# A change to a kernel

A Trainium2 kernel in raw Bass. Each change is traced through the code before it is run; then its result is given, and at the end why.

## The inputs

From the reference program:

~~~python
D_MODEL = 1024
BATCH = 1
SEQ = 1024
DEPTH = 2
DEC_BATCH = 1
DEC_SEQ = 32
PAST_LEN = 256
CHUNK = 64
QBLOCK = 128
HEAD_DIM = 64
N_RET = 6
N_FOX = 6
N_DIFF = 6
DIFF_QK = HEAD_DIM // 2
RET_W = N_RET * HEAD_DIM
FOX_W = N_FOX * HEAD_DIM
DIFF_W = N_DIFF * HEAD_DIM
MIX_W = RET_W + FOX_W + DIFF_W
IN_W = 4 * RET_W + 3 * FOX_W + N_FOX + 3 * DIFF_W
D_FF = 4 * D_MODEL
ROPE_THETA = 10000.0
EPS = 1e-6
FORGET_BIAS = 3.0
kernel_name = 'hybrid_streaming_encoder_step'
_drawn_inputs = setup_inputs
def setup_inputs(seed: int = 0) -> dict:
    key = jax.random.key(seed)
    ks = jax.random.split(key, 32)
    f32 = jnp.float32
    def nrm(k, shape, scale):
        return jax.random.normal(k, shape, f32) * scale
    return {
        'x_prompt': nrm(ks[0], (BATCH, SEQ, D_MODEL), 1.0),
        'x_sample': nrm(ks[1], (DEC_BATCH, DEC_SEQ, D_MODEL), 1.0),
        'cache_fox_k': nrm(ks[2], (DEPTH, DEC_BATCH, PAST_LEN, N_FOX, HEAD_DIM), 1.0),
        'cache_fox_v': nrm(ks[3], (DEPTH, DEC_BATCH, PAST_LEN, N_FOX, HEAD_DIM), 1.0),
        'cache_fox_logf': jax.nn.log_sigmoid(nrm(ks[4], (DEPTH, DEC_BATCH, PAST_LEN, N_FOX), 1.0) + FORGET_BIAS),
        'cache_diff_k': nrm(ks[5], (DEPTH, DEC_BATCH, PAST_LEN, N_DIFF, HEAD_DIM), 1.0),
        'cache_diff_v': nrm(ks[6], (DEPTH, DEC_BATCH, PAST_LEN, N_DIFF, HEAD_DIM), 1.0),
        'state_ret': nrm(ks[7], (DEPTH, DEC_BATCH, N_RET, HEAD_DIM, HEAD_DIM), 0.5),
        'c_prompt': nrm(ks[8], (BATCH, D_MODEL), 1.0),
        'c_sample': nrm(ks[9], (DEC_BATCH, D_MODEL), 1.0),
        'norm1_g': 1.0 + nrm(ks[10], (DEPTH, D_MODEL), 0.05),
        'norm2_g': 1.0 + nrm(ks[11], (DEPTH, D_MODEL), 0.05),
        'w_ada': nrm(ks[12], (DEPTH, D_MODEL, 6 * D_MODEL), D_MODEL ** -0.5),
        'b_ada': nrm(ks[13], (DEPTH, 6 * D_MODEL), 0.02),
        'w_in': nrm(ks[14], (DEPTH, D_MODEL, IN_W), D_MODEL ** -0.5),
        'b_forget': FORGET_BIAS + nrm(ks[15], (DEPTH, N_FOX), 0.1),
        'ret_norm_g': 1.0 + nrm(ks[16], (DEPTH, RET_W), 0.05),
        'ret_norm_b': nrm(ks[17], (DEPTH, RET_W), 0.02),
        'lam_q1': nrm(ks[18], (DEPTH, DIFF_QK), 0.1),
        'lam_k1': nrm(ks[19], (DEPTH, DIFF_QK), 0.1),
        'lam_q2': nrm(ks[20], (DEPTH, DIFF_QK), 0.1),
        'lam_k2': nrm(ks[21], (DEPTH, DIFF_QK), 0.1),
        'diff_norm_g': 1.0 + nrm(ks[22], (DEPTH, DIFF_W), 0.05),
        'w_out': nrm(ks[23], (DEPTH, MIX_W, D_MODEL), MIX_W ** -0.5),
        'w_up': nrm(ks[24], (DEPTH, D_MODEL, D_FF), D_MODEL ** -0.5),
        'w_down': nrm(ks[25], (DEPTH, D_FF, D_MODEL), D_FF ** -0.5),
        'final_g': 1.0 + nrm(ks[26], (D_MODEL,), 0.05),
    }
def setup_inputs(seed=0):
    import zlib
    import numpy as np
    out = dict(_drawn_inputs(seed))
    spreads = {}
    factors = {'cache_fox_logf': 12.008,
     'ret_norm_g': 3.54,
     'ret_norm_b': 8.0,
     'lam_q1': 3.147,
     'lam_q2': 2.898,
     'lam_k2': 5.83,
     'diff_norm_g': 2.706}
    for name, (base, spread) in spreads.items():
        noise = np.random.default_rng([zlib.crc32(name.encode()), seed]).standard_normal(out[name].shape)
        drawn = base * np.exp(spread * noise) if base else spread * noise
        out[name] = __import__('jax').numpy.asarray(drawn.astype(out[name].dtype))
    for name, factor in factors.items():
        out[name] = (out[name] * factor).astype(out[name].dtype)
    return out
~~~

## The kernel

This version passes the check below. Parts that the changes do not touch are left out, as marked.

~~~python
import numpy as np
import concourse.bass as bass
import concourse.mybir as mybir
D, FF, L = 1024, 4096, 2
TP, TS, PAST, CHUNK = 1024, 32, 256, 64
T = TP + TS
KB = D // 128
HD, PAIRS = 64, 3
GW = 352
GROUPS = T // GW
QT = 9
NKEY = T + PAST
# ... lines 13 to 19 left out
OUT1_BASE = 38
# ... lines 21 to 47 left out
PRODUCTS = key_products()
NP = len(PRODUCTS)
# ... lines 50 to 54 left out
DIFFS, FOXES = 12, 6
COMPS = DIFFS + FOXES
SLOTS = COMPS * NP
def component(u):
    return (2, u // 4, u % 4) if u < DIFFS else (1, (u - DIFFS) // 2, (u - DIFFS) % 2)
# ... lines 60 to 62 left out
def first_of(p):
    return 4 * p if p < 3 else DIFFS + 2 * (p - 3)
def last_of(p):
    return 4 * p + 3 if p < 3 else DIFFS + 2 * (p - 3) + 1
# ... lines 67 to 75 left out
ROW_LEAD, TURN_LAG = 8, 2
def ring_table():
    at = []
    for u in range(COMPS):
        for r in range(NR):
            at.append((NP * (u - 1) + r - ROW_LEAD, 0, "row", u, r))
        at.append((NP * (u - 1) + NR - 1 - ROW_LEAD + TURN_LAG, 1, "turn", u, 0))
    for j in range(3):
        for g in range(GROUPS):
            at.append((NP * (4 * j + 4) + 12, 2, "mean", j, g))
    for i in range(24):
        at.append((NP * DIFFS + 23 + i, 3, "out", i, 0))
    return sorted(at)
RING = ring_table()
NRING = len(RING)
FIRST_SLOT = RING[0][0]
# ... lines 92 to 97 stand in the diff
def loads_after(u):
    return {0: [6], 1: [7], 2: [8], 3: [9], 4: [10], 5: [11], 7: [12], 9: [13], 11: [14], 12: [15], 13: [16],
            14: [17]}.get(u, [])
STACK_DMAS = {2: 7, 1: 9}
def stacked(u):
    return sum(16 * STACK_DMAS[component(v)[0]] for v in range(u % 6, u + 1, 6))
STACKED = [stacked(12 + z) for z in range(6)]
P_ITEMS = 54
SLOT_OF = ([2, 0, 1, 1] * PAIRS + [0, 1, 0, 1] + [0, 1, 2, 3, 0, 1, 2, 0, 3] * 2 + [1, 2, 0, 1] + [2, 0, 1, 2])
class Chain:
    def __init__(self, eng, sem):
        self.eng, self.sem, self.k = eng, sem, 0
    def mark(self, ins):
        ins.then_inc(self.sem, 1)
        self.k += 1
        return self.k
    def link(self, ins):
        self.eng.wait_ge(self.sem, self.mark(ins))
# ... lines 116 to 123 left out
def build(nc, I, O):
# ... lines 125 to 169 left out
    vec = sb("vec", [128, L, 3, 3])
# ... lines 171 to 185 left out
    mix_hi, e = at("mix_hi", [128, PAIRS * T], F32R, region_a)
    mix_lo, region_b = at("mix_lo", [128, PAIRS * T], F32R, e)
# ... lines 188 to 240 left out
    za = [None, None]
    za[0], e = at("za0", [128, T], F32, e)
    za[1], e = at("za1", [128, T], F32, e)
    zb, e = at("zb", [128, T], F32, e)
    z_sq, e = at("z_sq", [128, T], F32, e)
# ... lines 246 to 254 left out
    def S(name):
        return nc.alloc_semaphore(name)
    passed, const_in, x_in, layer_in, act_self, dve_self, pool_hi = S("passed"), S("const_in"), S("x_in"), S("layer_in"), S("act_self"), S("dve_self"), S("pool_hi")
    pool_self = S("pool_self")
    act_done, dve_done = S("act_done"), S("dve_done")
    ada_in = [S(f"ada_in{i}") for i in range(ADA_SLOTS)]
    raw_in = [S("raw_in0"), S("raw_in1")]
    raw_used, w_ready, w_used = S("raw_used"), S("w_ready"), S("w_used")
    cond_exp, cond_ready = S("cond_exp"), S("cond_ready")
    ada_done, ada_part, mod_ps, mod_kept = S("ada_done"), S("ada_part"), S("mod_ps"), S("mod_kept")
    lam_dot, lam_exp = S("lam_dot"), S("lam_exp")
    sq_ready, sq_ready_dve, sq_used, rb_ready, tn_ready, hi_ready, lo_ready = [
        S(n) for n in ("sq_ready", "sq_ready_dve", "sq_used", "rb_ready", "tn_ready", "hi_ready", "lo_ready")]
    up_ps, up_relu, up_hi, up_lo, down_ps, down_kept, sq_kept = [
        S(n) for n in ("up_ps", "up_relu", "up_hi", "up_lo", "down_ps", "down_kept", "sq_kept")]
    out_ps, out_kept = S("out_ps"), S("out_kept")
    y_ready, y_out = S("y_ready"), S("y_out")
    f_ps, f_kept, f_sums, f_split, f_ln, f_z, f_log, f_turned, f_tok, f_cum, f_rows, f_wsplit, f_in, f_cache, f_out = [
        S(n) for n in ("f_ps", "f_kept", "f_sums", "f_split", "f_ln", "f_z", "f_log", "f_turned", "f_tok", "f_cum", "f_rows", "f_wsplit", "f_in",
                       "f_cache", "f_out")]
    M = [{n: S(f"ret_{n}") for n in (
        "proj", "qk_kept", "v_kept", "turned", "qkT_kept", "o_ps", "o_kept", "stat", "rstd", "normed", "mix_turned",
        "mix_hi_kept", "mix_lo_kept", "u_ps", "state_kept", "s_ps", "s_kept", "gate_ps", "gate_exp", "gate_kept", "y_pre",
        "y_gated", "decay_in", "state_in", "state_out")}]
    rows_in, rope_in, p_ps, p_kept, rot_in, rot_c, qk32, qk_hi, qk_lo, ck_in = [
        S(n) for n in ("rows_in", "rope_in", "p_ps", "p_kept", "rot_in", "rot_c", "qk32", "qk_hi", "qk_lo", "ck_in")]
    q_out, k_out = [S(f"q_out{p}") for p in range(6)], [S(f"k_out{p}") for p in range(6)]
    v_out = [S("v_out0"), S("v_out1")]
    stk_in = [S(f"stk_in{z}") for z in range(6)]
# ... lines 284 to 290 stand in the diff
    LAYER = [[(ada_bias[:, li], "b_ada"), (norm_g[:, li], "norm_g"), (vec[:, li], "vec"), (bias_f[:, li:li + 1], "b_forget"),
              (lam_v[:, li], "lam"), (lam_c[:, li], "c_lam")] for li in range(L)]
    def settle(e):
        e.sem_inc(passed, 1)
    def from_layer(name, li):
        src = I[name][ds(li, 1)]
        dims = "abcdef"[:len(src.shape) - 1]
        return src.rearrange(f"o {' '.join(dims)} -> (o {dims[0]}) {' '.join(dims[1:])}")
    def pair_ap(a, n):
        src = a[ds(n, 1)]
        dims = "abcdef"[:len(src.shape) - 1]
        return src.rearrange(f"o {' '.join(dims)} -> (o {dims[0]}) {' '.join(dims[1:])}")
    def begin(e, li, p):
        e.wait_ge(act_done, li * PHASES + (p + PRIME))
        e.wait_ge(dve_done, li * PHASES + (p + PRIME))
    PASSES = [(w_hi, 0), (w_lo, 0), (w_hi, 1)]
    def unit_passes(slot):
# ... lines 308 to 310 left out
    with nc.Block() as block:
        @block.sync
        def _(sp):
# ... lines 314 to 325 left out
            def stack_load(li, u):
# ... lines 327 to 340 left out
                else:
                    f, r = 2 * ((u - DIFFS) % 3), slice(64 * a, 64 * a + 64)
# ... lines 343 to 361 left out
            def row_load(li, u):
                m = component(u)[0]
                q = qb_[u % 6] if m == 2 else qb_[2 * ((u - DIFFS) % 3) + 1]
                r0 = 96 if m == 2 else 66
                sp.wait_ge(r_used, li * NRING + RING_INDEX["turn", u, 0] + 1)
# ... lines 367 to 369 left out
            def attend(li):
# ... lines 371 to 384 left out
                for u in range(COMPS):
                    if u + 1 < COMPS:
                        row_load(li, u + 1)
                    for w in loads_after(u):
                        sp.wait_ge(st, li * SLOTS + (u + 1) * NP)
# ... lines 390 to 392 left out
                        if w == DIFFS:
                            sp.wait_ge(f_rows, (li + 1) * 32)
                        stack_load(li, w)
                    for p in range(2, 6):
                        if u == last_of(p - 2) + 1:
                            sp.wait_ge(pv, li * SLOTS + u * NP)
# ... lines 399 to 403 left out
            for li in range(L):
                for u in range(OUT1_BASE + 1):
# ... lines 406 to 417 left out
        def _(pool):
            pool.sem_inc(raw_used, PRIME - 1)
            def split(li, u, uc, slot, width, used):
                pool.wait_ge(raw_in[uc % 2], (li * (NU // 2) + (u - uc % 2) // 2 + 1 if isinstance(u, int) else u) * 16)
                pool.wait_ge(w_used, used)
                settle(pool)
                hi, lo = (w3_hi[:], w3_lo[:]) if slot == 3 else (w_hi[:, slot, 0:width], w_lo[:, slot, 0:width])
                pool.tensor_copy(hi, raw[:, uc % 2, 0:width]).then_inc(pool_hi, 1)
                pool.wait_ge(pool_hi, 1)
                pool.sem_clear(pool_hi)
                pool.tensor_tensor(lo, raw[:, uc % 2, 0:width], hi.bitcast(F32), ALU.subtract).then_inc(w_ready, 1)
                pool.wait_ge(w_ready, li * NU + u + 1 if isinstance(u, int) else used_after[0])
                pool.sem_inc(raw_used, 1)
            def values_framed(li):
                pool.wait_ge(p_ps, (li + 1) * P_ITEMS)
                pool.memset(vb[0][:, :, 1, :], 1.0).then_inc(ones_set, 1)
# ... lines 434 to 461 stand in the diff
                w = ada_w[:, u % ADA_SLOTS, :]
                if u:
                    pool.wait_ge(ada_done, g * (2 * KB) + (2 * u + 2 * ADA_SLOTS))
                for q in range(2):
                    settle(pool)
                    last = pool.tensor_scalar(ada_acc[:, 1 if u else 0, q, :], w, cond[:, u, q:q + 1], None, ALU.mult)
                    last.then_inc(ada_part if u else ada_done, 1)
                for q in range(2 if u else 0):
                    pool.wait_ge(ada_part, ((li - 1) * ADA_CHUNKS + f) * (2 * KB - 2) + (2 * (u - 1) + q + 1))
                    settle(pool)
                    pool.tensor_tensor(ada_acc[:, 0, q, :], ada_acc[:, 0, q, :], ada_acc[:, 1, q, :],
                                       ALU.add).then_inc(ada_done, 1)
            used_after = [None]
            pool_own = Chain(pool, pool_self)
            link = pool_own.link
            for li in range(L):
                for u, slot in enumerate(SLOT_OF):
                    before = [v for v in range(u) if SLOT_OF[v] == slot]
                    last = before[-1] + 1 if before else 16 if slot == 3 else 0
                    if u == OUT2_BASE + 3:
# ... lines 482 to 490 stand in the diff
                with pool.Fori(0, MLP_CHUNKS) as f:
                    for u in range(8):
                        used_after[0] = f * 8 + (li * NU + MLP_BASE + u + 1)
                        split(li, f * 4 + (li * (NU // 2) + MLP_BASE // 2 + u // 2 + 1), u % 2, u % 2, UNIT,
                              f * 8 + (li * NU + MLP_BASE + u))
                        if li + 1 < L:
                            if u == 0:
                                pool.wait_ge(mod_ps, f + (li + 1) * ADA_CHUNKS)
                            ada_unit(li + 1, f, u)
        @block.tensor
        def _(pe):
            mm = nc.tensor.matmul
            turn = nc.tensor.transpose
            pe.sem_inc(w_used, 1)
            pe.sem_inc(sq_used, SQS)
            pe.wait_ge(const_in, 16 * len(CONSTS))
# ... lines 507 to 526 left out
            def pairs(li):
                s = M[0]
                settle(pe)
                with pe.Fori(0, PAIRS) as j:
# ... lines 531 to 545 left out
                    for t in range(QT):
# ... lines 547 to 552 left out
                        for k in range(KB):
                            for w, low in PASSES:
                                last = mm(ps[0:r, 6 + t % 2, 0:384], (h_lo if low else h_hi)[:, k * T + 128 * t:k * T + 128 * t + r],
                                          w[:, :, k * 128:(k + 1) * 128],
                                          start=(k == 0 and w is w_hi and not low), stop=(k == KB - 1 and low == 1))
# ... lines 558 to 574 left out
            def retention(s, n, ub):
# ... lines 576 to 585 left out
                for g in range(GROUPS):
                    for k in range(KB):
                        for w, low in PASSES:
                            last = mm(ps[:, GATE_BANK[g], 0:GW], w[:, 1, k * 128:(k + 1) * 128],
                                      (h_lo if low else h_hi)[:, k * T + g * GW:k * T + (g + 1) * GW],
                                      start=(k == 0 and w is w_hi and not low), stop=(k == KB - 1 and low == 1))
# ... lines 592 to 626 left out
            def out_tile(m, i, w_of, dst, k_groups):
                b, g = divmod(i, 3)
                for k in k_groups:
                    for y, (w, low) in enumerate(w_of):
                        last = mm(dst, w[:, k * 256 + b % 2 * 128:k * 256 + b % 2 * 128 + 128],
                                  (mix_lo if low else mix_hi)[:, k * T + g * GW:k * T + (g + 1) * GW],
                                  start=(k == 0 and y == 0), stop=(k == 2 and y == 2))
                return last
            def out_proj(m, li):
                begin(pe, li, OUT1 if m else OUT0)
                c, u0 = li * 2 + m, OUT1_BASE if m else RET_OUT
                if m:
                    pe.wait_ge(mixed, li * 6 + 6)
# ... lines 640 to 649 left out
            def forget_sums(li):
                pe.wait_ge(f_wsplit, li + 1)
                for g in range(GROUPS):
                    if g == 2:
                        pe.wait_ge(f_kept, li * 3 + 1)
                    for k in range(KB):
                        for w, low in ((wf_hi, 0), (wf_lo, 0), (wf_hi, 1)):
                            last = mm(ps[:, 6 + g % 2, 0:GW], w[:, 6 * k:6 * k + 128],
                                      (h_lo if low else h_hi)[:, k * T + g * GW:k * T + (g + 1) * GW],
                                      start=(k == 0 and w is wf_hi and not low), stop=(k == KB - 1 and low == 1))
# ... lines 660 to 685 left out
            def project(li):
# ... lines 687 to 692 left out
                def values(m):
                    pe.wait_ge(w_ready, li * NU + u[0] + 3)
                    for t in range(QT):
                        r, bank = rows(t), bank_free()
                        for k in range(KB):
                            for w, low in PASSES:
                                last = mm(ps[0:r, bank, 0:384], (h_lo if low else h_hi)[:, k * T + 128 * t:k * T + 128 * t + r],
                                          w[:, :, k * 128:(k + 1) * 128],
                                          start=(k == 0 and w is w_hi and not low), stop=(k == KB - 1 and low == 1))
# ... lines 702 to 709 left out
                def unit(released):
                    passes = unit_passes(SLOT_OF[u[0]])
                    pe.wait_ge(w_ready, li * NU + u[0] + 1)
                    for g in range(GROUPS):
                        bank = bank_free()
                        for k in range(KB):
                            for y, (w, low) in enumerate(passes):
                                last = mm(ps[:, bank, 0:GW], w[:, k * 128:(k + 1) * 128],
                                          (h_lo if low else h_hi)[:, k * T + g * GW:k * T + (g + 1) * GW],
# ... lines 719 to 732 left out
            def attend(li):
                pe.wait_ge(p_kept, (li + 1) * P_ITEMS)
                done_st, done_r, done_pv = li * SLOTS, li * NRING, li * SLOTS
                def operands(u, shifted):
                    if u < DIFFS:
                        return [(kb[u % 6], qb_[u % 6], 98 if shifted else 96)]
                    f = 2 * ((u - DIFFS) % 3)
                    return [(kb[f], qb_[f], 128), (kb[f + 1], qb_[f + 1], 68 if shifted else 66)]
                def score(s):
                    u, i = divmod(s, NP)
# ... lines 743 to 746 left out
                    if s >= 3:
                        pe.wait_ge(exped, li * (COMPS * EXPS) + exps_until(s - 3))
                    elif li:
                        pe.wait_ge(exped, li * (COMPS * EXPS))
# ... lines 751 to 763 left out
                def weigh(s):
                    u, i = divmod(s, NP)
                    qb, q0, w, keys, diagonal, first, end = PRODUCTS[i]
                    a = component(u)[2]
                    h, p = a if u >= DIFFS else a // 2, pair_of(u)
                    if s == NP * first_of(p):
                        pe.wait_ge(v_in[p % 2], li * 288 + (p // 2 + 1) * 96)
                        pe.wait_ge(ones_set, li * 2 + p % 2 + 1)
                    if first and u + ORDER_OF[qb]:
                        pe.wait_ge(blocked, li * (3 * COMPS) + [3 * u - 1, 3 * u, 3 * u + 1][qb])
                    pe.wait_ge(exped, li * (COMPS * EXPS) + exps_until(s))
# ... lines 775 to 780 left out
                def ring(q, what, u, r):
                    bank = 3 + q % 3
                    if q >= 3:
                        pe.wait_ge(r_used, done_r + q - 2)
# ... lines 785 to 798 left out
                    elif what == "turn":
                        pe.wait_ge(parts, li * COMPS + u + 1)
                        last = mm(ps[0:18, bank, 0:128], nm_parts[:].rearrange("p y t -> p (y t)"), ident[:], start=True, stop=True)
                    elif what == "mean":
                        if r == 0:
                            pe.wait_ge(z_squared, li * 3 + u + 1)
                        last = mm(ps[:, bank, 0:GW], head_mean[:], z_sq[:, r * GW:(r + 1) * GW], start=True, stop=True)
                    else:
                        if u == 0:
                            pe.wait_ge(mixed, li * 6 + 3)
# ... lines 809 to 815 left out
                for s in range(FIRST_SLOT, SLOTS):
# ... lines 817 to 822 left out
                    if s == OUT2_DONE:
                        pe.wait_ge(r_ps, done_r + RING_INDEX["out", 23, 0] + 1)
                        pe.sem_inc(w_used, 1)
            def mlp(li):
                settle(pe)
                with pe.Fori(0, MLP_CHUNKS) as f:
                    n = li * MLP_CHUNKS + f
                    ub = li * NU + f * 8 + MLP_BASE
                    for b in range(FB):
                        pe.wait_ge(w_ready, ub + (b + 1))
                        for g in range(GROUPS):
# ... lines 834 to 840 left out
                            for k in range(KB):
                                for w, low in PASSES:
                                    last = mm(ps[:, i % 6, 0:GW], w[:, b % 2, k * 128:(k + 1) * 128],
                                              (h_lo if low else h_hi)[:, k * T + g * GW:k * T + (g + 1) * GW],
                                              start=(k == 0 and w is w_hi and not low), stop=(k == KB - 1 and low == 1))
# ... lines 846 to 849 left out
                    for b in range(4):
                        pe.wait_ge(w_ready, ub + (b + 5))
                        for o in range(2):
                            for g in range(GROUPS):
# ... lines 854 to 860 left out
                                for k in range(FB):
                                    for w, low in PASSES:
                                        last = mm(ps[:, i % 6, 0:GW], w[:, b % 2, k * 256 + o * 128:k * 256 + o * 128 + 128],
                                                  (act_lo if low else act_hi)[:, k * T + g * GW:k * T + (g + 1) * GW],
                                                  start=(k == 0 and w is w_hi and not low), stop=(k == FB - 1 and low == 1))
# ... lines 866 to 890 left out
        def _(act):
            own_ = Chain(act, act_self)
            A = nc.scalar.activation
            eps, one, zero = consts[:, 0:1], consts[:, 1:2], consts[:, 2:3]
# ... lines 895 to 908 left out
            A(cond_e[:], cond[:], ACT.Exp, scale=-1.0, bias=zero).then_inc(cond_exp, 1)
# ... lines 910 to 913 left out
            def ada(li):
                begin(act, li, 0)
                if li == 0:
                    act.wait_ge(lam_dot, 2 * L)
                    A(lam_e[:], lam_s[:], ACT.Exp, bias=zero).then_inc(lam_exp, 1)
                done()
            def square(c, g, k):
                act.wait_ge(sq_used, c * 24 + (g * KB + k + 1))
                A(sq[:, (g * KB + k) % SQS, :], x[:, k * T + g * GW:k * T + (g + 1) * GW], ACT.Square,
                  bias=zero).then_inc(sq_ready, 1)
            def root(c, g):
                act.wait_ge(sq_used, c * 24 + ((g + 1) * KB + SQS))
                own_.link(A(rb[:, g % 2, :], ps[:, g, 0:GW], ACT.Ln, bias=eps))
                A(rb[:, g % 2, :], rb[:, g % 2, :], ACT.Exp, bias=zero, scale=-0.5).then_inc(rb_ready, 1)
            def norm(li, c, which, p):
# ... lines 929 to 935 left out
                for g in range(GROUPS):
# ... lines 937 to 939 left out
                    for k in range(KB):
                        act.wait_ge(tn_ready, c * 24 + (g * KB + k + 1))
                        for a, b, q in segments(g):
                            last = A(h_hi[:, k * T + a:k * T + b], tn[:, k % 2, a - g * GW:b - g * GW], ACT.Identity,
                                     bias=mod_of[li][:, shift + k, q:q + 1])
# ... lines 945 to 948 left out
            def pairs(li):
# ... lines 950 to 952 left out
                with act.Fori(0, PAIRS) as j:
                    n = li * PAIRS + j
                    def turned(t):
                        r, c0 = rows(t), 128 * t
                        act.wait_ge(s["turned"], n * 9 + (t + 1))
                        A(qT[:, c0:c0 + r], ps[:, 4 + t % 2, 0:r], ACT.Copy)
                        A(kT[:, c0:c0 + r], ps[:, 4 + t % 2, 128:128 + r], ACT.Copy).then_inc(s["qkT_kept"], 1)
                    for t in range(QT):
# ... lines 961 to 966 left out
                        A(v_tok[0:r, t, 0:3:2, :], ps[0:r, 6 + t % 2, 256:384].rearrange("p (h d) -> p h d", h=2),
                          ACT.Copy).then_inc(s["v_kept"], 1)
# ... lines 969 to 971 left out
                    for g in range(GROUPS):
                        act.wait_ge(s["gate_ps"], n * 3 + (g + 1))
                        z = gate[:, g * GW:(g + 1) * GW]
                        own_.link(A(z, ps[:, GATE_BANK[g], 0:GW], ACT.Exp, bias=zero, scale=-1.0))
                        own_.link(A(z, z, ACT.Ln, bias=one))
                        A(z, z, ACT.Exp, bias=zero, scale=-1.0).then_inc(s["gate_exp"], 1)
# ... lines 978 to 981 left out
                    own_.link(A(st2[:], st1[:], ACT.Ln, bias=eps, scale=1.0 / HD))
                    A(st2[:], st2[:], ACT.Exp, bias=zero, scale=-0.5).then_inc(s["rstd"], 1)
                    for i, (bank, c0, w) in enumerate(((4, 0, 512), (5, 512, 512), (3, 1024, 32))):
                        act.wait_ge(s["mix_turned"], n * 3 + (i + 1))
                        settle(act)
                        A(sq_r[:, c0:c0 + w], ps[:, bank, 0:w], ACT.Identity, bias=vec[:, li, 1, ds(j, 1)],
                          scale=vec[:, li, 0, ds(j, 1)]).then_inc(s["y_pre"], 1)
                        act.wait_ge(s["y_gated"], n * 3 + (i + 1))
                        A(mix_hi[:, ds(j * T + c0, w)], sq_r[:, c0:c0 + w], ACT.Copy).then_inc(s["mix_hi_kept"], 1)
# ... lines 991 to 993 left out
            def forget(li):
# ... lines 995 to 999 left out
                own_.link(A(fe[:], fe[:], ACT.Exp, bias=zero[0:6], scale=-1.0))
                table_set(LN_FINE)
                A(fe[:], fe[:], ACT.Ln, bias=one[0:6]).then_inc(f_ln, 1)
# ... lines 1003 to 1011 left out
            def project(li):
# ... lines 1013 to 1015 left out
                def evict(dst, width, r, scale):
                    act.wait_ge(p_ps, item[0] + 1)
                    A(dst, ps[0:r, item[0] % 6, 0:width], ACT.Copy, scale=scale).then_inc(p_kept, 1)
                    item[0] += 1
                def finish(n):
# ... lines 1021 to 1031 left out
                    A(hi32[y][:, 0:w], out32[y][:, 0:w], ACT.Copy).then_inc(qk_hi, 1)
# ... lines 1033 to 1092 left out
            def attend(li):
                ex, bl, pw = li * (COMPS * EXPS), li * (3 * COMPS), li * SLOTS
                act.wait_ge(v_out[0], (li + 1) * 128)
                def exps(s):
                    u, i = divmod(s, NP)
# ... lines 1098 to 1101 left out
                    if qb < 2:
                        A(pT[:, s % 3, 0:w], ps[:, s % 3, 0:w], ACT.Exp, bias=zero).then_inc(exped, 1)
                    else:
                        A(pT[0:TS, s % 3, 0:TS], ps[0:TS, s % 3, 0:TS], ACT.Exp, bias=zero[0:TS]).then_inc(exped, 1)
                        A(pT[:, s % 3, TS:3 * TS], ps[:, s % 3, TS:3 * TS], ACT.Exp, bias=zero).then_inc(exped, 1)
                def inverse(u, qb):
                    a = component(u)[2]
                    h = a if u >= DIFFS else a // 2
                    act.wait_ge(pv, pw + u * NP + LAST_OF[qb] + 1)
                    if u:
                        act.wait_ge(blocked, bl + 3 * (u - 1) + ORDER_OF[qb] + 1)
                    c0, w = BLOCK_COLS[qb]
                    d = inv[64 * h:64 * h + 64, c0:c0 + w]
                    own_.link(A(d, ps[64 - 64 * h:128 - 64 * h, BLOCK_BANK[qb], 0:w], ACT.Ln, bias=zero[0:64]))
                    A(d, d, ACT.Exp, bias=zero[64 * h:64 * h + 64], scale=-1.0).then_inc(inverted, 1)
                def rstd(j):
# ... lines 1118 to 1126 stand in the diff
                        inverse(u, 2)
                    if i == 2 and u:
                        inverse(u - 1, 1)
# ... lines 1130 to 1135 stand in the diff
                settle(act)
                with act.Fori(0, MLP_CHUNKS) as f:
                    n = li * MLP_CHUNKS + f
                    for b in range(FB):
                        for g in range(GROUPS):
                            i = b * 3 + g
                            act.wait_ge(up_ps, n * 12 + (i + 1))
                            if i >= 2:
                                act.wait_ge(sq_kept, n * 12 + (i - 1))
                            else:
                                act.wait_ge(up_lo, n * 12 + 1)
                            A(relu_b[:, i % 2, :], ps[:, i % 6, 0:GW], ACT.Relu, bias=zero).then_inc(up_relu, 1)
                            act.wait_ge(up_relu, n * 12 + (i + 1))
                            A(act_hi[:, b * T + g * GW:b * T + (g + 1) * GW], relu_b[:, i % 2, :], ACT.Square,
                              bias=zero).then_inc(up_hi, 1)
                done()
# ... lines 1152 to 1184 left out
        def _(dve):
            v = nc.vector
            own_ = Chain(dve, dve_self)
            link = own_.link
# ... lines 1189 to 1198 left out
            link(v.tensor_scalar(cond_e[:], cond_e[:], 1.0, None, ALU.add))
            link(v.reciprocal(cond_e[:], cond_e[:]))
            v.tensor_tensor(cond[:], cond[:], cond_e[:], ALU.mult).then_inc(cond_ready, 1)
# ... lines 1202 to 1206 left out
            def ada_unit(li, f, u, buf):
                g = li * ADA_CHUNKS + f
                dve.wait_ge(ada_in[u % ADA_SLOTS], (g * (KB // ADA_SLOTS) + (u // ADA_SLOTS + 1)) * 16)
                for q in range(2):
                    w, acc = ada_w[:, u % ADA_SLOTS, :], ada_acc[:, buf, q, :]
                    if u:
                        dve.wait_ge(ada_done, g * (2 * KB) + (2 * (u - 1) + q + 1 + 2 * ADA_SLOTS))
                        v.scalar_tensor_tensor(acc, w, cond[:, u, q:q + 1], acc, ALU.mult, ALU.add).then_inc(ada_done, 1)
                    else:
                        v.tensor_scalar(acc, w, cond[:, u, q:q + 1], None, ALU.mult).then_inc(ada_done, 1)
            def ada_kept(li, f):
# ... lines 1218 to 1220 left out
                v.tensor_tensor(mod_of[li][:, f * n:(f + 1) * n, :] if isinstance(f, int) else mod_of[li][:, ds(f * n, n), :],
                                ps[:, 7, 0:2 * n].rearrange("p (b s) -> p b s", b=n),
                                (ada_bias[:, li, f * n:(f + 1) * n] if isinstance(f, int) else ada_bias[:, li, ds(f * n, n)])
                                .unsqueeze(2).to_broadcast([128, n, 2]), ALU.add).then_inc(mod_kept, 1)
            def lambdas():
                for li in range(L):
                    for i in range(2):
                        v.tensor_tensor_reduce(lam_p[:], lam_v[:, li, 2 * i, :], lam_v[:, li, 2 * i + 1, :], 1.0, 0.0, ALU.mult,
                                               ALU.add, lam_s[:, li, i:i + 1]).then_inc(lam_dot, 1)
                        dve.wait_ge(lam_dot, li * 2 + (i + 1))
                    own_.mark(v.tensor_scalar(vec[:, li, 2, :], vec[:, li, 2, :], lam_c[:, li, 1:2], None, ALU.mult))
                dve.wait_ge(lam_exp, 1)
                for li in range(L):
                    link(v.tensor_tensor(lam_n[:, li:li + 1], lam_e[:, li, 1:2], lam_e[:, li, 0:1], ALU.subtract))
                    link(v.tensor_tensor(lam_n[:, li:li + 1], lam_n[:, li:li + 1], lam_c[:, li, 0:1], ALU.subtract))
            def ada(li):
# ... lines 1237 to 1249 left out
                for w in range(2):
                    own_.mark(v.scalar_tensor_tensor(scale_in[:, li, w, :, :], mod_of[li][:, 24 * w + 8:24 * w + 16, :], 1.0,
                                                     norm_g[:, li, w, :].unsqueeze(2).to_broadcast([128, KB, 2]),
                                                     ALU.add, ALU.mult))
                done()
            def square(c, k):
                dve.wait_ge(sq_used, c * 24 + (k + 1))
                v.tensor_tensor(sq[:, k % SQS, :], x[:, k * T:k * T + GW], x[:, k * T:k * T + GW],
                                ALU.mult).then_inc(sq_ready_dve, 1)
            def norm(li, c, which, p):
# ... lines 1260 to 1264 left out
                def scaled(i):
                    g, k = divmod(i, KB)
                    if k == 0:
                        dve.wait_ge(rb_ready, c * 3 + (g + 1))
                    if i >= 2:
                        dve.wait_ge(hi_ready, c * 24 + (i - 1))
                        dve.wait_ge(lo_ready, c * 24 + (i - 1))
                    for a, b, q in segments(g):
                        last = v.scalar_tensor_tensor(tn[:, k % 2, a - g * GW:b - g * GW], x[:, k * T + a:k * T + b],
                                                      scale_in[:, li, which, k, q:q + 1], rb[:, g % 2, a - g * GW:b - g * GW],
                                                      ALU.mult, ALU.mult)
                    last.then_inc(tn_ready, 1)
                scaled(0)
                for i in range(24):
                    g, k = divmod(i, KB)
                    if i + 1 < 24:
                        scaled(i + 1)
                    dve.wait_ge(hi_ready, c * 24 + (i + 1))
                    for a, b, q in segments(g):
                        last = v.scalar_tensor_tensor(h_lo[:, k * T + a:k * T + b], tn[:, k % 2, a - g * GW:b - g * GW],
                                                      mod_of[li][:, shift + k, q:q + 1], h_hi[:, k * T + a:k * T + b].bitcast(F32),
                                                      ALU.add, ALU.subtract)
# ... lines 1287 to 1289 left out
            def rotate(t, bank):
# ... lines 1291 to 1302 left out
                own_.mark(v.tensor_tensor(both[:, :, 0, :], src[:, :, 0, :], cos, ALU.mult))
                own_.mark(v.tensor_tensor(both[:, :, 1, :], src[:, :, 1, :], cos, ALU.mult))
                own_.mark(v.tensor_tensor(t2, src[:, :, 1, :], sin, ALU.mult))
                link(v.tensor_tensor(t1, src[:, :, 0, :], sin, ALU.mult))
                own_.mark(v.tensor_tensor(dst[:, :, 0, :], both[:, :, 0, :], t2, ALU.subtract))
                return v.tensor_tensor(dst[:, :, 1, :], both[:, :, 1, :], t1, ALU.add)
            def pairs(li):
# ... lines 1310 to 1315 left out
                with dve.Fori(0, PAIRS) as j:
                    n = li * PAIRS + j
                    for t in range(QT):
# ... lines 1319 to 1321 left out
                        link(rotate(t, 6 + t % 2))
                        for h in range(2):
                            last = v.tensor_scalar(o_tok[0:r, t, 64 * h:64 * h + 64],
                                                   qk_tok[0:r, t % 2, 128 + 64 * h:192 + 64 * h],
                                                   kw_t[0:r, t // 8, ds(j * 2 + h, 1)], None, ALU.mult)
# ... lines 1327 to 1331 left out
            def retention(s, n, j):
# ... lines 1333 to 1336 left out
                own_.mark(v.scalar_tensor_tensor(states[:, 18, :], states[:, 17, :], cd_t[:, 1, ds(j, 1)], ps[:, 2, 0:64],
                                                 ALU.mult, ALU.add))
                for c in range(16):
                    last = v.scalar_tensor_tensor(states[:, c + 1, :], states[:, c, :], cd_t[:, 0, ds(j, 1)],
                                                  ps[:, c % 2, 64 * (c // 2):64 * (c // 2) + 64], ALU.mult, ALU.add)
                    if c < 15:
                        link(last)
                last.then_inc(s["state_kept"], 1)
                for g in range(GROUPS):
                    z = gate[:, g * GW:(g + 1) * GW]
                    dve.wait_ge(s["gate_exp"], n * 3 + (g + 1))
                    v.tensor_tensor(z, z, ps[:, GATE_BANK[g], 0:GW], ALU.mult).then_inc(s["gate_kept"], 1)
                def decayed(i):
# ... lines 1350 to 1354 left out
                    v.tensor_tensor(s_mix[0:r, i % 2, 0:r], ps[0:r, 4 + i % 2, 0:r], decay[0:r, h, 0:r],
                                    ALU.mult).then_inc(s["s_kept"], 1)
                decayed(0)
                for i in range(18):
# ... lines 1359 to 1363 left out
                    v.tensor_scalar(o_tok[0:r, t, 64 * h:64 * h + 64], ps[0:r, 6 + i % 2, 0:64],
                                    qw_t[0:r, ds(j * 2 + h, 1)], None, ALU.mult).then_inc(s["o_kept"], 1)
            def post(s, n, j, li):
# ... lines 1367 to 1369 left out
                link(v.tensor_reduce(st3[:], o, AX.X, ALU.add))
                link(v.tensor_scalar(st3[:], st3[:], 1.0 / HD, None, ALU.mult))
                link(v.tensor_tensor(o, o, st3[:].unsqueeze(2).to_broadcast([128, 18, 64]), ALU.subtract))
                link(v.tensor_tensor(sqs, o, o, ALU.mult))
                v.tensor_reduce(st1[:], sqs, AX.X, ALU.add).then_inc(s["stat"], 1)
                dve.wait_ge(s["rstd"], n + 1)
                v.tensor_tensor(o, o, st2[:].unsqueeze(2).to_broadcast([128, 18, 64]), ALU.mult).then_inc(s["normed"], 1)
                for i, (bank, c0, w) in enumerate(((4, 0, 512), (5, 512, 512), (3, 1024, 32))):
# ... lines 1378 to 1381 left out
                    v.tensor_tensor(y, y, gate[:, c0:c0 + w], ALU.mult).then_inc(s["y_gated"], 1)
                    dve.wait_ge(s["mix_hi_kept"], n * 3 + (i + 2))
                    v.tensor_tensor(mix_lo[:, ds(j * T + c0, w)], y, mix_hi[:, ds(j * T + c0, w)].bitcast(F32),
                                    ALU.subtract).then_inc(s["mix_lo_kept"], 1)
            def residual(i, o, g, gain, out_sem, bank=None):
                bank = i % 6 if bank is None else bank
                for a, b, q in segments(g):
                    xs = x[:, o + a:o + b] if isinstance(o, int) else x[:, ds(o + a, b - a)]
                    gs = gain(q)
                    last = v.scalar_tensor_tensor(xs, ps[:, bank, a - g * GW:b - g * GW], gs, xs, ALU.mult, ALU.add)
# ... lines 1392 to 1400 left out
            def forget(li):
                dve.wait_ge(f_in, (li + 1) * 48)
                link(v.tensor_copy(wf_hi[:], wf_raw[:]))
                v.tensor_tensor(wf_lo[:], wf_raw[:], wf_hi[:].bitcast(F32), ALU.subtract).then_inc(f_wsplit, 1)
                for g in range(GROUPS):
                    dve.wait_ge(f_ps, li * 3 + g + 1)
                    v.tensor_scalar(fz[:, g * GW:(g + 1) * GW], ps[0:6, 6 + g % 2, 0:GW], bias_f[:, li:li + 1], None,
                                    ALU.add).then_inc(f_kept, 1)
                dve.wait_ge(f_kept, li * 3 + 3)
                v.scalar_tensor_tensor(fe[:], fz[:], -1.0, fz[:], ALU.mult, ALU.max).then_inc(f_z, 1)
                dve.wait_ge(f_z, li + 1)
                link(v.tensor_scalar(fz[:], fz[:], 0.0, None, ALU.min))
                dve.wait_ge(f_ln, li + 1)
                v.tensor_tensor(fz[:], fz[:], fe[:], ALU.subtract).then_inc(f_log, 1)
# ... lines 1415 to 1425 left out
                link(v.tensor_copy(cum_hi[:], cum[:]))
                v.tensor_tensor(cum_lo[:], cum[:], cum_hi[:].bitcast(F32), ALU.subtract).then_inc(f_split, 1)
            def project(li):
# ... lines 1429 to 1431 left out
                for n in range(12):
                    p, y = divmod(n, 2)
                    if n < 6:
# ... lines 1435 to 1441 left out
                        v.tensor_tensor(out, straight[:], rope_t[:, 0, :], ALU.mult).then_inc(rot_c, 1)
                        dve.wait_ge(rot_in, (li * 6 + n + 1) * 128)
                        link(v.tensor_tensor(crossed[:], crossed[:], rope_t[:, 1, :], ALU.mult))
                        dve.wait_ge(rot_c, li * 6 + n + 1)
                        v.tensor_tensor(out, out, crossed[:], ALU.add).then_inc(qk32, 1)
# ... lines 1447 to 1451 left out
                    v.tensor_tensor(lo32[y][:, 0:w], out32[y][:, 0:w], hi32[y][:, 0:w].bitcast(F32),
                                    ALU.subtract).then_inc(qk_lo, 1)
                done()
            def attend(li):
                bl = li * (3 * COMPS)
                def ring(q, what, u, r):
                    bank = 3 + q % 3
                    dve.wait_ge(r_ps, li * NRING + q + 1)
# ... lines 1460 to 1467 left out
                    elif what == "mean":
                        last = v.tensor_scalar(z_sq[:, r * GW:(r + 1) * GW], ps[:, bank, 0:GW], consts[:, 0:1], None, ALU.add)
                    else:
                        b, g = divmod(u, 3)
                        residual(u, b * T, g, lambda c: mod_of[li][:, 16 + b, c:c + 1], r_used, bank)
                    if what != "out":
                        last.then_inc(r_used, 1)
                    if what == "row" and r == NR - 1:
                        dve.wait_ge(r_used, li * NRING + q + 1)
                        link(v.tensor_tensor(nm[:], pm[:, 0, :], pm[:, 1, :], ALU.min))
                        link(v.tensor_copy(nm_hi[:], nm[:]))
                        own_.mark(v.tensor_copy(nm_parts[:, 0, :], nm_hi[:].bitcast(F32)))
                        v.tensor_tensor(nm_parts[:, 1, :], nm[:], nm_hi[:].bitcast(F32), ALU.subtract).then_inc(parts, 1)
                def block(u, qb):
                    m, j, a = component(u)
                    h, p = a if m == 1 else a // 2, pair_of(u)
                    dst = zb if m == 2 and a % 2 else za[p % 2]
                    if a == 0 and qb == 0 and (p >= 2 or li):
                        dve.wait_ge(mixed, li * 6 + p - 1)
                    if m == 2 and a == 1 and qb == 0 and (j or li):
                        dve.wait_ge(lam_added, li * 3 + j)
                    if u == 0 and qb == 0:
                        dve.wait_ge(q_out[5], (li + 1) * 32)
                        dve.wait_ge(k_out[5], (li + 1) * 48)
                    dve.wait_ge(inverted, bl + 3 * u + ORDER_OF[qb] + 1)
                    c0, w = BLOCK_COLS[qb]
# ... lines 1494 to 1504 stand in the diff
                            block(u - 1, 2)
                        if i == 3 and u:
# ... lines 1507 to 1512 stand in the diff
                settle(dve)
                with dve.Fori(0, MLP_CHUNKS) as f:
                    n = li * MLP_CHUNKS + f
                    for b in range(FB):
                        for g in range(GROUPS):
                            i = b * 3 + g
                            dve.wait_ge(up_relu, n * 12 + (i + 1))
                            v.tensor_tensor(sq_b[:, i % 2, :], relu_b[:, i % 2, :], relu_b[:, i % 2, :],
                                            ALU.mult).then_inc(sq_kept, 1)
                            dve.wait_ge(sq_kept, n * 12 + (i + 1))
                            dve.wait_ge(up_hi, n * 12 + (i + 1))
                            c0 = b * T + g * GW
                            v.tensor_tensor(act_lo[:, c0:c0 + GW], sq_b[:, i % 2, :], act_hi[:, c0:c0 + GW].bitcast(F32),
                                            ALU.subtract).then_inc(up_lo, 1)
                    dve.wait_ge(up_lo, n * 12 + 13)
                    for i in range(24):
# ... lines 1529 to 1548 left out
            for g in range(GROUPS):
                dve.wait_ge(rb_ready, 2 * L * 3 + g + 1)
                for k in range(KB):
                    xs = x[:, k * T + g * GW:k * T + (g + 1) * GW]
                    v.scalar_tensor_tensor(xs, xs, final_g[:, k:k + 1], rb[:, g % 2, :], ALU.mult, ALU.mult).then_inc(
# ... lines 1554 to 1591 left out
def laid_out(i):
# ... lines 1593 to 1624 left out
    a["vec"] = c(np.stack([blocks(i[n]) for n in ("ret_norm_g", "ret_norm_b", "diff_norm_g")], 2))
# ... lines 1626 to 1667 left out
~~~

## The check

Each version is built for the chip and then run in the instruction-level simulator with its race detector on. The run must end, and the outputs must be finite and agree with the reference within bounds. A version can fail by a data race, a semaphore race, a deadlock, NaN or inf, wrong values, a read of memory that it has not written, or a refusal by the build. The simulator fills memory that was never written with NaN and refuses most reads of bytes that still belong to an earlier tile.

## Change 1, to the kernel above

~~~diff
--- before.py
+++ after.py
@@ -92,6 +92,7 @@
 RING_AT = {s: [(q, e[2], e[3], e[4]) for q, e in enumerate(RING) if e[0] == s] for s in range(FIRST_SLOT, SLOTS)}
 RING_INDEX = {(e[2], e[3], e[4]): q for q, e in enumerate(RING)}
 OUT2_DONE = RING[RING_INDEX["out", 23, 0]][0] + 2
+HIGH_AT = [NP * 5 + 8, NP * 9 + 8, NP * 13 + 8, OUT2_DONE + 1, NP * 16 + 6]
 EXPS = NP + 1
 def exps_until(s):
     return s // NP * EXPS + s % NP + 1 + (s % NP >= SAMPLE_AT)
@@ -284,7 +285,8 @@
     v_in, nm_in = [S("v_in0"), S("v_in1")], [S("nm_in0"), S("nm_in1")]
     ones_set, r_ps, r_used, parts, st, exped, pv, inverted, blocked = [
         S(n) for n in ("ones_set", "r_ps", "r_used", "parts", "st", "exped", "pv", "inverted", "blocked")]
-    lam_added, z_squared, rstd_kept, mixed = [S(n) for n in ("lam_added", "z_squared", "rstd_kept", "mixed")]
+    lam_added, z_squared, rstd_kept, z_scaled, mix_high, mixed = [
+        S(n) for n in ("lam_added", "z_squared", "rstd_kept", "z_scaled", "mix_high", "mixed")]
     CONSTS = [(ident[:], "c_ident"), (mean_of[:], "c_mean"), (ident_bf[:], "c_ident_bf"), (mask_bf[:], "c_mask"),
               (head_mean[:], "c_head_mean"), (rope_r[:], "c_rope_r"), (kw_t[:], "c_kw"), (qw_t[:], "c_qw"),
               (cd_t[:], "c_cd"), (consts[:], "c_consts"), (final_g[:], "final_g"), (cond[:], "c")]
@@ -434,28 +436,11 @@
                 pool.wait_ge(q_out[5], (li + 1) * 32)
                 pool.wait_ge(k_out[5], (li + 1) * 48)
                 pool.memset(vb[1][:, :, 1, :], 1.0).then_inc(ones_set, 1)
-            def kept(li, p, j):
-                z = za[p % 2]
-                link(pool.tensor_copy(mix_hi[:, j * T:(j + 1) * T], z[:]))
-                pool.tensor_tensor(mix_lo[:, j * T:(j + 1) * T], z[:], mix_hi[:, j * T:(j + 1) * T].bitcast(F32),
-                                   ALU.subtract).then_inc(mixed, 1)
             def combined(li, j):
-                z, g = za[j % 2], vec[:, li, 2, j:j + 1]
+                z = za[j % 2]
                 pool.wait_ge(blocked, li * (3 * COMPS) + 3 * (4 * j + 4))
                 link(pool.tensor_scalar(zb[:], zb[:], lam_n[:, li:li + 1], None, ALU.mult))
-                ins = pool.tensor_tensor(z[:], z[:], zb[:], ALU.add)
-                ins.then_inc(lam_added, 1)
-                pool.wait_ge(lam_added, li * 3 + j + 1)
-                pool.tensor_tensor(z_sq[:], z[:], z[:], ALU.mult).then_inc(z_squared, 1)
-                link(pool.tensor_scalar(z[:], z[:], g, None, ALU.mult))
-                pool.wait_ge(rstd_kept, li * 3 + j + 1)
-                link(pool.tensor_tensor(z[:], z[:], z_sq[:], ALU.mult))
-                kept(li, j, j)
-            def fox_kept(li, j):
-                pool.wait_ge(blocked, li * (3 * COMPS) + 3 * (DIFFS + 2 * j + 2))
-                if j == 0:
-                    pool.wait_ge(r_used, li * NRING + RING_INDEX["out", 23, 0] + 1)
-                kept(li, 3 + j, j)
+                pool.tensor_tensor(z[:], z[:], zb[:], ALU.add).then_inc(lam_added, 1)
             def ada_unit(li, f, u):
                 g = li * ADA_CHUNKS + f
                 pool.wait_ge(ada_in[u % ADA_SLOTS], (g * (KB // ADA_SLOTS) + (u // ADA_SLOTS + 1)) * 16)
@@ -482,9 +467,6 @@
                         values_framed(li)
                         for j in range(3):
                             combined(li, j)
-                    if u >= OUT1_BASE + 2:
-                        for j in ((0,) if u == OUT1_BASE + 2 else (1, 2)):
-                            fox_kept(li, j)
                     split(li, u, u, slot, UNIT, li * NU + (last + 1))
                 pool_own.restart(settle)
                 settle(pool)
@@ -1118,9 +1100,24 @@
                     act.wait_ge(r_used, li * NRING + RING_INDEX["mean", j, 2] + 1)
                     own_.link(A(z_sq[:], z_sq[:], ACT.Ln, bias=zero))
                     A(z_sq[:], z_sq[:], ACT.Exp, bias=zero, scale=-0.5).then_inc(rstd_kept, 1)
+                def squared(j):
+                    act.wait_ge(lam_added, li * 3 + j + 1)
+                    A(z_sq[:], za[j % 2][:], ACT.Square, bias=zero).then_inc(z_squared, 1)
+                def high(p):
+                    if p < 3:
+                        act.wait_ge(z_scaled, li * 3 + p + 1)
+                    else:
+                        act.wait_ge(blocked, bl + 3 * (last_of(p) + 1))
+                        if p == 3:
+                            act.wait_ge(r_used, li * NRING + RING_INDEX["out", 23, 0] + 1)
+                    A(mix_hi[:, p % 3 * T:(p % 3 + 1) * T], za[p % 2][:], ACT.Copy).then_inc(mix_high, 1)
                 for s in range(SLOTS):
                     u, i = divmod(s, NP)
                     exps(s)
+                    if s in HIGH_AT:
+                        high(HIGH_AT.index(s))
+                    if i == 9 and u in (4, 8, 12):
+                        squared((u - 4) // 4)
                     if i == 7:
                         inverse(u, 0)
                     if i == 12:
@@ -1130,6 +1127,7 @@
                     if i == 4 and u in (5, 9, 13):
                         rstd((u - 5) // 4)
                 inverse(COMPS - 1, 1)
+                high(5)
                 done()
             def mlp(li):
                 begin(act, li, MLP)
@@ -1494,11 +1492,25 @@
                     v.tensor_tensor(dst[64 * h:64 * h + 64, c0:c0 + w],
                                     ps[64 * h:64 * h + 64, BLOCK_BANK[qb], 0:w],
                                     inv[64 * h:64 * h + 64, c0:c0 + w], ALU.mult).then_inc(blocked, 1)
+                def scaled(j):
+                    z = za[j % 2]
+                    dve.wait_ge(rstd_kept, li * 3 + j + 1)
+                    v.scalar_tensor_tensor(z[:], z[:], vec[:, li, 2, j:j + 1], z_sq[:], ALU.mult,
+                                           ALU.mult).then_inc(z_scaled, 1)
+                def low(p):
+                    dve.wait_ge(mix_high, li * 6 + p + 1)
+                    cols = slice(p % 3 * T, (p % 3 + 1) * T)
+                    v.tensor_tensor(mix_lo[:, cols], za[p % 2][:], mix_hi[:, cols].bitcast(F32),
+                                    ALU.subtract).then_inc(mixed, 1)
                 for s in range(FIRST_SLOT, SLOTS):
+                    if s - 2 in HIGH_AT:
+                        low(HIGH_AT.index(s - 2))
                     for q, what, u, r in RING_AT[s]:
                         ring(q, what, u, r)
                     if s >= 0:
                         u, i = divmod(s, NP)
+                        if i == 6 and u in (5, 9, 13):
+                            scaled((u - 5) // 4)
                         if i == 8:
                             block(u, 0)
                         if i == 0 and u:
@@ -1507,6 +1519,7 @@
                             block(u - 1, 1)
                 block(COMPS - 1, 2)
                 block(COMPS - 1, 1)
+                low(5)
                 done()
             def mlp(li):
                 begin(dve, li, MLP)
~~~

### Trace

1. The hunks, in order.
- `HIGH_AT`: five slots at which ACT writes a high half.
- Semaphores: `z_scaled` and `mix_high` are added.
- Pool: `kept`, `fox_kept` and the tail of `combined` go. Pool now touches only `za`, `zb`, `lam_n` and `lam_added`.
- Pool loop: the `fox_kept` calls before units `OUT1_BASE + 2` and later go.
- ACT: `squared` (`za` to `z_sq`) and `high` (`za` to `mix_hi`) are added, with calls in the slot loop and `high(5)` at the end.
- DVE: `scaled` (`za`, `vec`, `z_sq`) and `low` (`za`, `mix_hi` to `mix_lo`) are added, with calls in the slot loop and `low(5)` at the end.

2. Slot numbers. The `PRODUCTS` table is left out. The test `i == 12` needs NP of at least 13, so 13 is the sample value. `OUT2_DONE` is 156+23+23+2 = 204. `HIGH_AT` is 73, 125, 177, 205, 214, and SLOTS is 234. The list is increasing, so `index` gives p = 0 to 4 in time order, and `mix_high` counts p+1. DVE runs `low(p)` at 75, 127, 179, 207, 216, all inside the loop. With NP = 14 the list is 78, 134, 190, 217, 230, which is still ordered.

3. Does the first diff pair close without a cycle? `blocked` reaches 12 with `block(3,1)` at DVE slot 55 (u=4, i=3). Pool then scales `zb`, links, adds, and raises `lam_added` to 1. ACT `squared(0)` stands at slot 61, after `exps(61)`. PE mean products sit at slot 64 behind `z_squared` 1, and DVE writes `z_sq` there after `r_ps`. ACT `rstd(0)` at slot 69 waits for `r_used` of mean 2. DVE `scaled(0)` at 71 waits for `rstd_kept` 1. ACT `high(0)` at 73 waits for `z_scaled` 1, and DVE `low(0)` at 75 waits for `mix_high` 1. Each wait looks back at least two slots, and the `exps` of the current slot precedes ACT's wait. No cycle appears. For j=2 the same slots are 159, 165, 168, 173, 175, 177, 179.

4. Is `z_sq` overwritten too early? `squared(1)` at slot 113 overwrites what DVE `scaled(0)` read. ACT has already passed `high(0)` at 73, which waited for `z_scaled` 1, so that read is complete. `squared(2)` at 165 follows `high(1)` at 125. In layer 1 `squared(0)` follows `high(2)` of layer 0. PE reads of `z_sq` are behind `r_ps`, `r_used` and `rstd`.

5. Is `za` safe? Pool's add ends at `lam_added`, which ACT awaits before reading. DVE `scaled` writes in place after `rstd_kept`; that chain passes through `z_squared`, so ACT's read has finished. `high` reads after `z_scaled`, and `low` reads after `mix_high`, which also orders DVE's own write before DVE's own read. The Trainium skill warns that program order does not make a same-engine read-after-write safe on VectorE; the round trip through ACT supplies the completion. For reuse, `block` waits for `mixed` at `p - 1`: p=2 at slot 112 needs 1 (slot 75), p=3 at 164 needs 2 (slot 127), p=4 at 190 needs 3 (slot 179), p=5 at 216 needs 4 (slot 207). `low(4)` runs at the start of slot 216. Every needed `low` is earlier on DVE, so DVE does not wait for its own future.

6. Is `zb` safe? The next pair's `block` with a=1 waits for `lam_added` j, and Pool raises it only after its last read of `zb`. That wait is printed context and the increment remains.

7. Fox halves. `high(3)` at slot 205 waits for `blocked` 42. `block(13,1)` is at slot 185. It also waits for `r_used` of out 23, which DVE reaches at slot 202. ACT has already issued exps through 205, so PE can reach slot 202. `high(4)` at 214 waits for `blocked` 48, reached at DVE slot 211 (u=16, i=3), whose `inverse(15,1)` ACT issued at 210. The final `high(5)` follows `inverse(17,1)` and waits for 54, after the two tail blocks, and DVE `low(5)` comes after them. These waits all look backward.

8. Is `mix_hi` or `mix_lo` rewritten while PE reads it? The out products start after `mixed` 3, and their last read precedes `r_ps` and `r_used` of out 23. ACT waits on that in `high(3)`, and later ACT writes follow. DVE writes `mix_lo` columns 0 in `low(3)` after `mix_high` 4, which carries that order. DVE's reads of `mix_hi` in `low(0)` to `low(2)` reached PE through `mixed` 3, so they also precede `high(3)`. The earlier retention halves were read in OUT0; the line order of the phases is left out, but attention starts behind `act_done` and `dve_done`.

9. Waits lost with the Pool code. `values_framed` waited for `q_out[5]` and `k_out[5]`; it stays, and DVE waits for both in `block(0,0)`, so ACT gets them through `lam_added` or `z_scaled`. `fox_kept` held Pool before unit 40. Unit 40 takes slot 1, last held by unit 37, so `split` asks `w_used` for 39, that is the initial 1 plus 38 units; the last of these is raised at `OUT2_DONE` after `r_ps` of out 23. The other increments are left out. Unit 41 asks for 40, hence a unit of OUT1. The first MLP unit asks for 42, again inside OUT1, which begins after both engines finish attention. Pool running ahead gains no new freedom over these buffers.

10. Does PE's consumer still count right? `mixed` gets six increments per layer: five in the loop and one at the tail. `out_proj` calls `begin` and then waits for `li * 6 + 6`. `lam_added`, `z_squared` and `z_scaled` get three per layer, matching `li * 3`. `z_squared` and `mixed` change owner entirely, so neither has mixed incrementers.

11. Operands and values. ACT Square and Copy from SBUF to SBUF are legal; `mix_hi` as F32R by ACT Copy already occurs in `pairs`, as does the DVE subtract with the F32 view. `scaled` computes (z·g)·rstd, the former product. `vec[:, li, 2, j:j+1]` is a per-partition scalar; DVE itself scaled it in `lambdas`, and the later `link` calls wait for a count that includes those marks. All tiles start at partition 0, so no quadrant mismatch arises. Square shares the Ln/Exp flow already used by `norm`. Two semaphores leave the count below the 256 on the core, of which some are reserved.

12. Weighing. The riskiest new access is ACT's write of `mix_hi` for the first fox pair over columns that the out products read; `act.wait_ge(r_used, li * NRING + RING_INDEX["out", 23, 0] + 1)` closes it. The `z_sq` reuse is closed by `high` waiting for `z_scaled`. Residual doubt rests on left-out lines about `w_used` and phase order. The forecast is that the version passes.

Verdict before the run: it passes the check (chance of passing: 83 in 100).

### Result

The version passed the check. It also gave the right result on a Trainium2 chip.

## Why change 1 passed

A near version deadlocked:

~~~text
DeadlockException: Deadlock detected!
simulate(): machine quiescent with 17 timeline(s) still parked — deadlock:
  core 0 I-15739: parked on SemWait { wait: SyncWait { sync_type: semaphore, id: 225, ant_name: Some("pv"), wait_mode: sem_ge_imm, wait_value: Some(180), wait_reg: None }, receive_overhead_ns: 4 }
  core 0 I-1593: parked on SemWait { wait: SyncWait { sync_type: semaphore, id: 118, ant_name: Some("w_used"), wait_mode: sem_ge_imm, wait_value: Some(36), wait_reg: None }, receive_overhead_ns: 8 }
[cut]
~~~

From that version to this one:

~~~diff
--- before.py
+++ after.py
@@ -1504,10 +1504,10 @@
                                     ALU.subtract).then_inc(mixed, 1)
                 for s in range(FIRST_SLOT, SLOTS):
+                    if s - 2 in HIGH_AT:
+                        low(HIGH_AT.index(s - 2))
                     for q, what, u, r in RING_AT[s]:
                         ring(q, what, u, r)
                     if s >= 0:
                         u, i = divmod(s, NP)
-                        if s - 2 in HIGH_AT:
-                            low(HIGH_AT.index(s - 2))
                         if i == 6 and u in (5, 9, 13):
                             scaled((u - 5) // 4)
~~~

The place that could most easily have broken is slot 179, taking NP as 13. `at.append((NP * DIFFS + 23 + i, 3, "out", i, 0))` puts out product 0 at 156+23 = 179. `HIGH_AT[2]` is 177, so `low(2)` falls at 179 as well.

Before out product 0, PE runs `pe.wait_ge(mixed, li * 6 + 3)`, and the third increment of `mixed` is `low(2)`'s. DVE's `ring` first waits for `r_ps`, which PE raises only after that product. The rule comes from the code: DVE must issue `low(2)` before it waits for out 0 of the same slot. The passing version does so by placing `if s - 2 in HIGH_AT:` ahead of `for q, what, u, r in RING_AT[s]:`.

The near version has these in the other order, so DVE waits for PE and PE for DVE's later `low(2)`. The printed message shows only two other parked waits. `pv` 180 is likely ACT at the start of unit 14 (exps of slot 182), beyond PE's stop. `w_used` 36 is likely Pool before unit 37, whose slot 1 was last held by unit 34, one that the blocked out products likely release. NP is not printed, but 13 is the only value for which the printed slots make the old order stop and the new one run.

The trace in hindsight. The forecast was right, but no step made the deciding comparison. Step 5 put `low(2)` at 179 and step 8 noted that the out products start "after `mixed` 3". Neither placed out 0 at 179 too, where the order inside one DVE slot decides.

Step 3 is false in "Each wait looks back at least two slots": DVE's `r_ps` wait for the mean products at slot 64 is for PE work of that same slot 64, zero slots back. The trace's slot numbers recount correctly for NP 13. Step 1's "Pool now touches only" holds for `combined` alone: Pool still splits weights into `w_hi` and `w_lo`, sets `vb` and accumulates `ada_acc`.

Step 9 rested on left-out `w_used` lines and step 8 on unprinted phase order; the clean run settles both for the simulator. The chip result was right as well.

To carry over. When a step of a software pipeline moves to another engine, compare the slot of each producer with the slot of its first consumer; where they are equal, check the statement order inside that slot against any wait that depends on the consumer.
